# A change to a kernel

A Trainium2 kernel in raw Bass. Each change is traced through the code before it is run; then its result is given, and at the end why.

## The inputs

From the reference program:

~~~python
D_MODEL = 1024
BATCH = 1
SEQ = 256
DEPTH = 1
DEC_BATCH = 8
DEC_SEQ = 4
PAST_LEN = 2048
PAGE_SIZE = 128
POOL_WINDOWS = (2, 4, 8, 16)
POOL_GROUPS = len(POOL_WINDOWS)
POOL_GROUP_DIM = 128
POOL_DIM = POOL_GROUPS * POOL_GROUP_DIM
POOL_BUF = max(POOL_WINDOWS) - 1
N_HEADS = 8
HEAD_DK = 128
HEAD_DV = 128
QK_DIM = N_HEADS * HEAD_DK
V_DIM = N_HEADS * HEAD_DV
CONV_WIDTH = 4
CONV_DIM = 2 * QK_DIM + V_DIM
DELTA_CHUNK = 64
N_GROUPS = 4
EXPERTS_PER_GROUP = 8
N_EXPERTS = N_GROUPS * EXPERTS_PER_GROUP
TOP_K = 2
D_EXPERT = 256
IN_DIM = POOL_DIM + CONV_DIM + 2 * N_HEADS + V_DIM + 2 * D_MODEL
SPLITS = [int(s) for s in np.cumsum([POOL_DIM, CONV_DIM, N_HEADS, N_HEADS, V_DIM, D_MODEL])]
EPS = 1e-6
kernel_name = 'hybrid_pool_gdn_hmoe_step'
_drawn_inputs = setup_inputs
def setup_inputs(seed: int = 0) -> dict:
    key = jax.random.key(seed)
    ks = jax.random.split(key, 28)
    f32 = jnp.float32
    L = DEPTH
    def nrm(k, shape, scale):
        return jax.random.normal(k, shape, f32) * scale
    dt = jax.random.uniform(ks[11], (L, N_HEADS), f32, 0.001, 0.1)
    return {
        'x_prompt': nrm(ks[0], (BATCH, SEQ, D_MODEL), 1.0),
        'x_sample': nrm(ks[1], (DEC_BATCH, DEC_SEQ, D_MODEL), 1.0),
        'cache_pool': nrm(ks[2], (L, DEC_BATCH, POOL_BUF, POOL_DIM), 1.0),
        'cache_conv': nrm(ks[3], (L, DEC_BATCH, CONV_WIDTH - 1, CONV_DIM), 1.0),
        'state_delta': nrm(ks[4], (L, DEC_BATCH, N_HEADS, HEAD_DK, HEAD_DV), 0.3),
        'norm1_w': 1.0 + nrm(ks[5], (L, D_MODEL), 0.02),
        'w_in': nrm(ks[6], (L, D_MODEL, IN_DIM), D_MODEL ** -0.5),
        'w_pool': nrm(ks[7], (L, POOL_GROUPS, POOL_GROUP_DIM, POOL_GROUP_DIM), POOL_GROUP_DIM ** -0.5),
        'pool_scale': 1.0 + nrm(ks[8], (L, POOL_DIM), 0.1),
        'w_conv': nrm(ks[9], (L, CONV_WIDTH, CONV_DIM), CONV_WIDTH ** -0.5),
        'a_log': jnp.log(jax.random.uniform(ks[10], (L, N_HEADS), f32, 1.0, 16.0)),
        'dt_bias': jnp.log(jnp.expm1(dt)),
        'o_norm_w': 1.0 + nrm(ks[12], (L, HEAD_DV), 0.02),
        'w_branch_pool': nrm(ks[13], (L, POOL_DIM, D_MODEL), POOL_DIM ** -0.5),
        'w_branch_delta': nrm(ks[14], (L, V_DIM, D_MODEL), V_DIM ** -0.5),
        'w_out': nrm(ks[15], (L, D_MODEL, D_MODEL), D_MODEL ** -0.5),
        'norm2_w': 1.0 + nrm(ks[16], (L, D_MODEL), 0.02),
        'w_router_group': nrm(ks[17], (L, D_MODEL, N_GROUPS), D_MODEL ** -0.5),
        'b_router_group': nrm(ks[18], (L, N_GROUPS), 0.01),
        'w_router_expert': nrm(ks[19], (L, D_MODEL, N_GROUPS, EXPERTS_PER_GROUP), D_MODEL ** -0.5),
        'b_router_expert': nrm(ks[20], (L, N_GROUPS, EXPERTS_PER_GROUP), 0.01),
        'w_gate': nrm(ks[21], (L, N_EXPERTS, D_MODEL, D_EXPERT), D_MODEL ** -0.5),
        'w_up': nrm(ks[22], (L, N_EXPERTS, D_MODEL, D_EXPERT), D_MODEL ** -0.5),
        'w_down': nrm(ks[23], (L, N_EXPERTS, D_EXPERT, D_MODEL), D_EXPERT ** -0.5),
        'final_norm_w': 1.0 + nrm(ks[24], (D_MODEL,), 0.02),
    }
def setup_inputs(seed=0):
    import zlib
    import numpy as np
    out = dict(_drawn_inputs(seed))
    spreads = {}
    factors = {'b_router_expert': 5.374, 'final_norm_w': 2.856}
    for name, (base, spread) in spreads.items():
        noise = np.random.default_rng([zlib.crc32(name.encode()), seed]).standard_normal(out[name].shape)
        drawn = base * np.exp(spread * noise) if base else spread * noise
        out[name] = __import__('jax').numpy.asarray(drawn.astype(out[name].dtype))
    for name, factor in factors.items():
        out[name] = (out[name] * factor).astype(out[name].dtype)
    return out
~~~

## The kernel

This version passes the check below. Parts that the changes do not touch are left out, as marked.

~~~python
from contextlib import ExitStack
import concourse.bass as bass
from concourse import mybir
F32 = mybir.dt.float32
I32 = mybir.dt.int32
U32 = mybir.dt.uint32
ALU = mybir.AluOpType
ACT = mybir.ActivationFunctionType
AX = mybir.AxisListType
P = 128
D = 1024
KD = D // P
TP = 256
BD, TD = 8, 4
TS = BD * TD
# ... lines 16 to 19 left out
DK = 128
NG = 4
PBUF = 15
CW = 4
NQKV = 3 * H
POOL_C, QKV_C = 0, NG * P
AB_C = QKV_C + NQKV * P
Z_C = AB_C + 2 * H
GATE_C = Z_C + H * P
NE, NGR, EPG = 32, 4, 8
FE = 256
QE = 4
CAP = P // QE
ROUNDS = -(-T // CAP)
QUADS = NE // QE
MORE_MAX = (ROUNDS - 1) * QUADS // 2
FAR = 1.0e6
NEVER = -1.0e30
LOW = -3.0e38
RW = 8 + NE
EPS = 1e-6
SLOT = 8 * 256
RA = 6
PROJ = ([QKV_C + P * c for c in range(NQKV)] + [POOL_C + P * g for g in range(NG)]
        + [Z_C + P * h for h in range(H)] + [GATE_C + P * m for m in range(2 * KD)])
N_V, N_POOL, N_Z, N_GATE, N_PROJ = 2 * H, NQKV, NQKV + NG, NQKV + NG + H, len(PROJ)
IN_ITEMS = N_PROJ // 2
BP_ITEMS, BD_ITEMS, WO_ITEMS = 2, 4, 4
A_ITEMS = IN_ITEMS + BP_ITEMS + BD_ITEMS + WO_ITEMS
ARENA = 50560
CE = CW - 1 + TP
EW = CE + BD * (CW - 1 + TD)
PE0 = PBUF + TP
EPW = PE0 + BD * (PBUF + TD)
NACC = EW - (CW - 1)
RAWC = CE - (CW - 1)
RAWN = EW - RAWC
LEAD_GATES = 9
Z_AHEAD = 2
LATE_GATES = range(N_GATE + LEAD_GATES, N_PROJ)
TILE, HALF = 32, P // 2
BESIDE = 2
N_MERGE, N_YEV = 10, 5
GROUPS = [(c, hg) for c in range(2) for hg in range(2)]
# ... lines 64 to 70 stand in the diff
N_SLOTS = 16
WO_STEPS = [(2, None)] + [(t, j) for t in range(2) for j in range(WO_ITEMS)]
LAST_STEP = len(WO_STEPS) - 1
ORDER = (2, 0, 1)
LOGIT_BANK, RANK_BANK = {2: 6, 0: 7, 1: 6}, {2: 6, 0: 7, 1: 7}
ROW_BANK = (5, 6, 7, 2)
PIECES = [(0, 0), (1, 0), (0, 1), (1, 1), (2, None)]
NY = len(PIECES)
PEEL = 2
FIRST_TURNS, TURN = 1 + NT + 2, 1 + 2 + 1 + NT
def hybrid_step(nc, x_prompt, x_sample, cache_pool, cache_conv, state_delta, norm1_w, w_in, w_pool,
                pool_scale, w_conv, a_log, dt_bias, o_norm_w, w_branch_pool, w_branch_delta, w_out,
                norm2_w, w_router_group, b_router_group, w_router_expert, b_router_expert, w_gate,
                w_up, w_down, final_norm_w, y_prompt, y_sample, new_pool_prompt, new_conv_prompt,
                new_delta_prompt, new_pool_sample, new_conv_sample, new_delta_sample):
    x_rows = [x_prompt[0, 0:P, :], x_prompt[0, P:TP, :], x_sample.rearrange("b t d -> (b t) d")]
    y_rows = [y_prompt[0, 0:P, :], y_prompt[0, P:TP, :], y_sample.rearrange("b t d -> (b t) d")]
    def dram(name, shape, dt=F32):
        return nc.dram_tensor(name, shape, dt, kind="Internal").ap()
    def image(name):
        flat = dram(name, (8 * (16 * 2 * H * P + 16),))
        blocks = flat.rearrange("(m r) -> m r", m=8)[:, 0:16 * 2 * H * P]
        return (flat[0:P * 2 * H * P].rearrange("(p n) -> p n", p=P),
                blocks.rearrange("m (j g i) -> m j g i", j=16, g=2 * H)[:, :, :, 0:16])
    a_image, a_blocks = image("a_image")
    x_image = dram("x_image", (P, 2 * H * TILE))
    with ExitStack() as ctx:
        def sb(name, shape, dt=F32):
            return ctx.enter_context(nc.sbuf_tensor(name, shape, dt))
        def sem(name):
            return ctx.enter_context(nc.semaphore(name))
        ps = [ctx.enter_context(nc.psum_tensor(f"ps{i}", [P, 512], F32)) for i in range(8)]
        arena = sb("arena", [P, ARENA])
        class Cut:
            def __init__(self, at):
                self.at = at
            def take(self, n, parts=P):
                self.at += n
                assert self.at <= ARENA, self.at
                return arena[0:parts, self.at - n:self.at]
        slots = [arena[:, SLOT * i:SLOT * (i + 1)] for i in range(2 * RA)]
        low = Cut(RA * SLOT)
        AT = low.take(2 * H * P).rearrange("p (g i) -> p g i", i=P)
        X = low.take(2 * H * P)
        XT = low.take(2 * H * P).rearrange("p (g i) -> p g i", i=P)
# ... lines 116 to 163 left out
        lower = high.take(TILE)
# ... lines 165 to 180 left out
        kq, vnq = quads(wk.take(2 * P)), quads(wk.take(2 * P))
        vx = rb_room4.rearrange("p (b e) -> p b e", b=BD)
# ... lines 183 to 186 left out
        def by_tile(v, n):
            return v.rearrange("p (g c) -> p g c", c=n)
        Xc, Yt = by_tile(X[:, 0:2 * H * TILE], TILE), by_tile(X[:, 6 * H * TILE:8 * H * TILE], TILE)
        half = by_tile(X[:, 2 * H * TILE:6 * H * TILE], HALF)
        X64, Y64 = half[0:HALF], half[HALF:P]
        XTc = by_tile(arena[:, work0 + 256:work0 + 256 + 2 * H * TILE], TILE)
# ... lines 193 to 272 left out
        state = [v if i < 2 else (v.rearrange("p r h i -> p (r h i)") if i == 2 else v).rearrange("p (b v) -> p b v", b=BD)
                 for i, v in enumerate(homes)]
# ... lines 275 to 295 left out
        S = Sems()
# ... lines 297 to 313 left out
        def _(sp):
# ... lines 315 to 317 left out
            def diagonal_blocks():
# ... lines 319 to 325 left out
                for m in range(8):
                    to = x_image[16 * m:16 * m + 16, :].rearrange("i (g c) -> g i c", c=TILE)
# ... lines 328 to 331 left out
                sp.dma_start(X[:, 0:2 * H * TILE], x_image).then_inc(S["diag"], 16)
            for i in range(A_ITEMS):
# ... lines 334 to 349 left out
                if i == RA + 15:
                    sp.wait_ge(S["memsets"], 1)
                    sp.dma_start(x_image, X[:, 0:2 * H * TILE]).then_inc(S["diag"], 16)
# ... lines 353 to 359 left out
            def gates(q, first, u):
                sp.wait_ge(S["m_gate"], q - 1)
                for e, s in enumerate(ODD_GATES if u else EVEN_GATES):
                    part_load(q, w_gate, first + e, s)
            def ups_downs(q, first):
                sp.wait_ge(S["m_up"], q)
                for e, s in enumerate(UPS):
                    part_load(q, w_up, first + e, s)
                sp.wait_ge(S["m_dn1"], q)
                for e, s in enumerate(DOWNS):
# ... lines 370 to 372 left out
            for e, s in enumerate(EVEN_GATES):
                part_load(0, w_gate, e, s)
            sp.wait_ge(S["bd_dve"], KD)
            for e, s in enumerate(UPS):
                part_load(0, w_up, e, s)
            for e, s in enumerate(DOWNS):
# ... lines 379 to 384 left out
            for e, s in enumerate(ODD_GATES):
# ... lines 386 to 408 left out
        def _(pool):
# ... lines 410 to 435 left out
            link(nc.gpsimd.memset(lower[:, TILE // 2:TILE], 0.0))
            for q in range(7, 0, -1):
                v = lower[:, 0:TILE // 2]
                link(nc.gpsimd.affine_select(out=v, in_=v, compare_op=ALU.is_ge, fill=float(q % 2 == 0), base=-16 * q,
                                             pattern=[[0, TILE // 2]], channel_multiplier=1))
# ... lines 441 to 494 left out
            def row_masks():
                for i, v in enumerate((g_, brk, rqk[:, :, 0:H])):
# ... lines 497 to 500 left out
            def own_columns(j):
                for g in range(SET):
                    for i, c in enumerate((SET * j + g, H + SET * j + g)):
# ... lines 504 to 509 left out
            for h in range(H):
                if h >= 1:
                    pool.wait_ge(S["rows"], h)
                for j, (mask, v) in enumerate(((triU, g_[:, 0:2, h]), (ident, brk[:, 0:2, h]))):
# ... lines 514 to 521 left out
                if h == 2:
                    nc.gpsimd.memset(XT, 0.0).then_inc(S["memsets"], 1)
# ... lines 524 to 526 left out
            nc.gpsimd.memset(X[:, 2 * H * TILE:6 * H * TILE], 0.0).then_inc(S["memsets"], 1)
            pool.wait_ge(S["sub_done"], 1)
            for h in range(H):
                nc.gpsimd.tensor_tensor(state[h], state[h], eGd[:, h, :].unsqueeze(2).to_broadcast([P, BD, P]),
                                        ALU.mult).then_inc(S["sd_mul"], 1)
# ... lines 532 to 544 left out
            for n, (t, j) in enumerate(WO_STEPS):
# ... lines 546 to 560 left out
            for k in range(4):
                v = cf[:, :, k:k + 1] if k < 2 else w12[:, :, k - 2:k - 1]
                for t, m in enumerate(TILES):
# ... lines 564 to 567 left out
        def _(act):
# ... lines 569 to 581 left out
            def load_states(j):
                for h in range(SET * j, SET * j + SET):
                    act.dma_start(state[h], state_delta[0, :, h].rearrange("b k v -> k b v")).then_inc(S[f"s_in{j}"], 16)
# ... lines 585 to 714 left out
                if h == 1:
                    act.wait_ge(S["stage_out"], 16 * 2 * (1 + BD))
                    load_states(1)
            evac(N_Z + Z_AHEAD + H)
            for n in range(N_GATE + 3, N_GATE + LEAD_GATES):
                evac(n)
            def flat(v):
                return v.rearrange("p g c -> p (g c)")
            def inner_copies():
                act.wait_ge(S["merge"], 1)
                act.wait_ge(S["memsets"], 4)
                for i in range(2):
                    own = slice(TILE * i, TILE * i + TILE)
                    nc.scalar.activation(X64[own, :, own], Xc[own], ACT.Copy).then_inc(S["xt_ev"], 1)
            def y_middle():
                act.wait_ge(S["y_pe"], 2)
                for i in (3, 1):
                    own = slice(TILE * i, TILE * i + TILE)
                    nc.scalar.activation(flat(Yt[own]), ps[2][own, :], ACT.Copy).then_inc(S["y_ev"], 1)
            def y_outer():
                act.wait_ge(S["y_pe"], 3)
                nc.scalar.activation(flat(Y64[:, 0:H]), ps[2][HALF:P, :], ACT.Copy).then_inc(S["y_ev"], 1)
            def outer_back():
                act.wait_ge(S["xx_pe"], 3)
                nc.scalar.activation(XT[0:HALF, 0:H, HALF:P], by_tile(ps[3][0:HALF, :], HALF), ACT.Copy,
                                     scale=-1.0).then_inc(S["merge"], 1)
            for i, chained in enumerate((None, inner_copies, y_middle, None, y_outer, outer_back, None)):
                if i != 1 and chained:
                    chained()
                evac(LATE_GATES[i])
                if i == 1:
                    chained()
            def scan_vn(n):
                act.wait_ge(S["vn_pe"], n + 1)
                nc.scalar.activation(vn4, ps[3][:, :], ACT.Copy).then_inc(S["vn_ev"], 1)
            def o_squares(n):
                c, hg = GROUPS[n]
                act.wait_ge(S["o_pe"], n + 1)
                for i in range(SET):
                    h = SET * hg + i
                    nc.scalar.activation(oTok[:, c, h * P:(h + 1) * P], ps[4][:, P * i:P * i + P], ACT.Square,
                                         scale=rqk[:, c, h:h + 1], accum_out=oss[:, c, h:h + 1]).then_inc(S["osq"], 1)
            def o_root(n, v):
                act.wait_ge(S["o_mean"], n + 1)
# ... lines 759 to 765 stand in the diff
            for j in range(2):
                nc.scalar.activation(tmpq[:, j], oq[:, j], ACT.Square, accum_out=oss[:, 2, j:j + 1]).then_inc(S["osq"], 1)
            for n, (c, hg) in enumerate(GROUPS):
                scan_vn(n)
                if n == 0:
                    o_root(0, orr[:, 2, 0:2])
                o_squares(n)
                o_root(n + 1, orr[:, c, SET * hg:SET * hg + SET])
                if n < 2:
                    store_states(range(SET * n, SET * n + SET))
            act.wait_ge(S["s_ev"], len(GROUPS))
            act.dma_start(new_delta_prompt[0, 0].rearrange("h k v -> k h v"), St).then_inc(S["out_dma"], 16)
            act.wait_ge(S["y_done"], N_Y)
            for n in range(2):
                act.dma_start(x2[:, n, :], x_rows[n]).then_inc(S["x_in"], 16)
            for j in range(4):
                act.dma_start(x2s[TS * j:TS * j + TS, :], x_rows[2][:, 256 * j:256 * j + 256]).then_inc(S["x_in"], 16)
            def norm_rows(full_to, packed_to, w, done):
                act.dma_start(full_to, w.partition_broadcast(P)).then_inc(S[done], 16)
                for j in range(4):
                    act.dma_start(packed_to[TS * j:TS * j + TS, :],
                                  w[256 * j:256 * j + 256].partition_broadcast(TS)).then_inc(S[done], 16)
            norm_rows(n2b, n2bs, norm2_w[0], "nb_in")
            def step_square(n):
                t, j = WO_STEPS[n]
                act.wait_ge(S["wo_dve"], n + 1)
                src = x2s if t == 2 else x2[:, t, 256 * j:256 * j + 256]
                nc.scalar.activation(xgT_room[:, 256 * (n % 8):256 * (n % 8) + 256], src, ACT.Square,
                                     accum_out=oss[:, t, 0 if t == 2 else j:(0 if t == 2 else j) + 1]).then_inc(S["wo_sq"], 1)
            def flip_evac(n):
                t, j = WO_STEPS[n]
                act.wait_ge(S["h2_t"], n + 1)
                if t == 2:
                    nc.scalar.activation(h2T[:, :, TP:T].rearrange("p (g c) t -> p c g t", c=2),
                                         ps[2][:, 0:256].rearrange("p (c g t) -> p c g t", c=2, g=4), ACT.Copy).then_inc(S["h2_ev"], 1)
                else:
                    nc.scalar.activation(h2T[:, 2 * j:2 * j + 2, P * t:P * t + P],
                                         ps[2 + n % 2][:, 0:256].rearrange("p (c t) -> p c t", c=2), ACT.Copy).then_inc(S["h2_ev"], 1)
            def root(t):
                act.wait_ge(S["z_dve"], 2 * ORDER.index(t) + 1)
                nc.scalar.activation(rs1[:, t:t + 1], rs1[:, t:t + 1], ACT.Sqrt).then_inc(S["z_root"], 1)
            def scale_rows(t):
                act.wait_ge(S["z_dve"], 2 * ORDER.index(t) + 2)
                act.wait_ge(S["xp_pool"], {2: 1, 0: 5, 1: 9}[t])
# ... lines 810 to 867 left out
            for j, (t, half) in enumerate(PIECES):
                act.wait_ge(S["m_yadd"], end * (2 * NY) + (j + 1 - NY))
                src = x2s if t == 2 else x2[:, t, 512 * half:512 * half + 512]
                n = src.shape[1]
                to = lead[:, t:t + 1] if half == 0 else tail_sq[:, t:t + 1]
# ... lines 873 to 880 left out
        def _(pe):
# ... lines 882 to 924 left out
            def squares_back():
                pe.wait_ge(S["ss_sc"], 1)
                for t, m in enumerate(TILES):
# ... lines 928 to 936 left out
            for n in range(NQKV + 1):
# ... lines 938 to 957 left out
                if n == 3:
                    pe.wait_ge(S["masks"], 2)
                    pe.wait_ge(S["ab_ev"], 1)
                    for t, m in enumerate(TILES):
# ... lines 962 to 1012 left out
            QUAD = [slice(TS * g, TS * g + TS) for g in range(SET)]
            def sample_rows():
                pe.wait_ge(S["decrb"], 3)
                pe.wait_ge(S["wp_ev"], NG)
                for g, own in enumerate(QUAD):
                    mm(ps[7][own, 0:6 * TS], ones[0:TS, 0:TS], rbd[:, g].rearrange("p r j i -> p (r j i)"), start=True, stop=True)
                for h in range(H):
                    j, g = divmod(h, SET)
                    at = 6 * TS + 2 * TS * j
                    last = mm(ps[7][QUAD[g], at:at + 2 * TS].rearrange("p (r t) -> p r t", r=2), qkvT[:, H + h, TP:T],
                              qkvT[:, h:h + H + 1:H, TP:T], start=True, stop=True)
                last.then_inc(S["dec_pe"], 1)
            def sample_tiles(n, at, w, left, right):
                pe.wait_ge(S["decdve"], n)
                for j in range(2):
                    for g, own in enumerate(QUAD):
                        last = mm(ps[7][own, at + w * j:at + w * j + w], left[own, j, :], right(own, j), start=True, stop=True)
                last.then_inc(S["dec_pe"], 1)
            def state_products(j):
                pe.wait_ge(S["newp_ev"], 2)
                pe.wait_ge(S["zb"], j + 1)
                pe.wait_ge(S[f"s_in{j}"], 16 * SET)
                for i in range(2):
                    for b_ in range(BD):
                        for g, own in enumerate(QUAD):
                            at = 2 * P * i + P * j
                            last = mm(ps[2][own, at:at + P], zb[:, g, i, TS * b_:TS * b_ + TS], state[SET * j + g][:, b_, :],
                                      start=(b_ == 0), stop=(b_ == BD - 1))
                last.then_inc(S["sd_pe"], 1)
            def sample_flips():
                pe.wait_ge(S["decdve"], 5)
                for i, c in enumerate((2 * H, H)):
                    for h in range(H):
                        j, g = divmod(h, SET)
                        at = 2 * P * i + P * j
                        last = mm(ps[7][QUAD[g], at:at + P], qkvT[:, c + h, TP:T], ident, start=True, stop=True)
                last.then_inc(S["dec_pe"], 1)
            pe.wait_ge(S["silu"], 3 * NQKV)
            for h in range(H):
                proj(N_Z + Z_AHEAD + h)
                prep(h)
                if h == 0:
                    sample_rows()
                if h == 2:
                    sample_tiles(2, 0, TS, Nq, lambda own, j: ident[own, own])
                if h == 3:
                    sample_tiles(3, 2 * TS, TS, tq, lambda own, j: Nq[own, j, :])
                if h == 4:
                    sample_tiles(4, 0, TS, IAq, lambda own, j: N2q[own, j, :])
                    state_products(0)
                if h == 5:
                    sample_flips()
            proj(N_Z + Z_AHEAD + H)
            state_products(1)
            for n in range(N_GATE + 3, N_GATE + LEAD_GATES):
                proj(n)
                if n == N_GATE + 3:
                    sample_tiles(7, 0, P, TTq, lambda own, j: Rq[own, j, :])
                if n == N_GATE + 4:
                    sample_tiles(8, 2 * P, P, aqq, lambda own, j: vnq[own, j, :])
            TILES_AT = [slice(TILE * i, TILE * i + TILE) for i in range(4)]
            def share(k):
# ... lines 1075 to 1089 stand in the diff
                if k == BESIDE:
                    pe.wait_ge(S["diag"], 16 * 19)
                    pe.wait_ge(S["prep_done"], H)
                for g in share(k):
                    for own in TILES_AT:
                        last = mm(ps[3][own, TILE * g:TILE * g + TILE], AT[own, g, own], Xc[own, g, :], start=True, stop=True)
                if k == KD - 1:
                    last.then_inc(S["y_pe"], 1)
            def inner_xx(k):
                if k == BESIDE:
                    pe.wait_ge(S["y_ev"], 1)
                    pe.wait_ge(S["xt_ev"], 1)
                for g in share(k):
                    for own in TILES_AT:
                        last = mm(ps[4][own, TILE * g:TILE * g + TILE], XTc[own, g, :], Yt[own, g, :], start=True, stop=True)
                if k == KD - 1:
                    last.then_inc(S["xx_pe"], 1)
# ... lines 1107 to 1112 stand in the diff
                                  Xc[TILES_AT[a], g, :], start=True, stop=True)
                if k == KD - 1:
                    last.then_inc(S["y_pe"], 1)
            def middle_xx(k):
# ... lines 1117 to 1133 stand in the diff
                              start=True, stop=True)
                if k == KD - 1:
                    last.then_inc(S["y_pe"], 1)
            def outer_xx(k):
                if k == BESIDE:
                    pe.wait_ge(S["merge"], 8)
                    pe.wait_ge(S["y_ev"], N_YEV)
                for g in share(k):
                    last = mm(ps[3 + g // H][0:HALF, HALF * (g % H):HALF * (g % H) + HALF], Y64[:, g, :], XT[HALF:P, g, HALF:P],
                              start=True, stop=True)
                if k == KD - 1:
# ... lines 1145 to 1152 stand in the diff
                pe.wait_ge(S["R_done"], n)
                for i, h in heads:
                    last = flip(ps[2][:, P * i:P * i + P], qkvT[:, 2 * H + h, P * c:P * c + P], P)
                last.then_inc(S["v_pe"], 1)
                pe.wait_ge(S["kd_done"], n)
                for i, h in heads:
                    last = flip(ps[5][:, P * i:P * i + P], qkvT[:, H + h, P * c:P * c + P], P)
                last.then_inc(S["k_pe"], 1)
                if c == 1:
                    pe.wait_ge(S["s_ev"], hg + 1)
                    for i, h in heads:
                        last = mm(ps[0][:, P * i:P * i + P], qkvT[:, H + h, P:TP], St[:, h, :], start=True, stop=True)
                    last.then_inc(S["ks_pe"], 1)
            def scan_b(n):
                c, hg = GROUPS[n]
                pe.wait_ge(S["R_done"], n + 1)
                pe.wait_ge(S["vn_ev"], n)
                if n == 0:
                    pe.wait_ge(S["merge"], N_MERGE)
                for i in range(SET):
                    last = mm(ps[3][:, P * i:P * i + P], XT[:, 2 * (SET * hg + i) + c, :], R4[:, P * i:P * i + P], start=True, stop=True)
                last.then_inc(S["vn_pe"], 1)
            def scan_c(n):
                c, hg = GROUPS[n]
                pe.wait_ge(S["vn_ev"], n + 1)
                pe.wait_ge(S["on"], n + 1 if n else 0)
                for i in range(SET):
                    h = SET * hg + i
                    o = ps[4][:, P * i:P * i + P]
                    if c == 1:
                        mm(o, qkvT[:, h, P:TP], St[:, h, :], start=True, stop=False)
                    last = mm(o, aqT[:, 2 * h + c, :], vn4[:, P * i:P * i + P], start=(c == 0), stop=True)
# ... lines 1185 to 1191 stand in the diff
                    last = mm(ps[6][:, P * i:P * i + P], kd4[:, P * i:P * i + P], vn4[:, P * i:P * i + P], start=True, stop=True)
                last.then_inc(S["s_pe"], 1)
            def sample_out():
                pe.wait_ge(S["on"], 1)
                for j in range(2):
                    last = flip(ps[7][:, P * j:P * j + P], oq[:, j], P)
                last.then_inc(S["ot_pe"], 1)
            def scan_out(n):
                c, hg = GROUPS[n]
                pe.wait_ge(S["on"], n + 2)
                pe.wait_ge(S["y_done"], n + 1)
                for i in range(SET):
                    h = SET * hg + i
                    last = flip(ps[7][:, P * i:P * i + P], oTok[:, c, h * P:(h + 1) * P], P)
                last.then_inc(S["ot_pe"], 1)
            def ring_wait(item):
                pe.wait_ge(ring_in[item % RA], 16 * (item // RA + 1))
            def branch_pool(d):
                item = IN_ITEMS + d // 4
                if d % 4 == 0:
                    ring_wait(item)
                if d >= 1:
                    pe.wait_ge(S["bp_dve"], d if d < 4 else d - 1)
                w = slots[item % RA].rearrange("p (k n) -> p k n", k=NG)
                for k in range(NG):
                    last = mm(ps[BP_BANK[d]][:, 0:T], w[:, k, P * (d % 4):P * (d % 4) + P], ypT[:, k, :],
                              start=(k == 0), stop=(k == NG - 1))
                last.then_inc(S["bp_pe"], 1)
            pe.wait_ge(S["proj_free"], free[N_PROJ - 1])
            scan_a(0)
            scan_b(0)
            branch_pool(0)
            scan_c(0)
            scan_a(1)
            scan_b(1)
            branch_pool(1)
            scan_c(1)
            scan_a(2)
            branch_pool(2)
            scan_b(2)
            sample_out()
            scan_c(2)
            scan_a(3)
            branch_pool(3)
            scan_b(3)
            scan_out(0)
            scan_c(3)
            scan_out(1)
            branch_pool(4)
            scan_out(2)
            branch_pool(5)
            branch_pool(6)
            scan_out(3)
            branch_pool(7)
            pe.wait_ge(S["y_done"], N_Y)
            for d in range(KD):
                item = IN_ITEMS + BP_ITEMS + d // 2
                if d % 2 == 0:
                    ring_wait(item)
                if d >= 2:
                    pe.wait_ge(S["bd_dve"], d - 1)
                w = slots[item % RA].rearrange("p (k n) -> p k n", k=KD)
                for k in range(KD):
                    last = mm(ps[2 + d % 2][:, 0:T], w[:, k, P * (d % 2):P * (d % 2) + P], zT[:, k, :],
                              start=(k == 0), stop=(k == KD - 1))
                last.then_inc(S["bd_pe"], 1)
            pe.wait_ge(S["bd_dve"], KD)
            pe.wait_ge(S["cols"], 1)
            pe.wait_ge(S["bd_dve"], KD + 1)
            def wo_half(n, ks):
                t, j = WO_STEPS[n]
                bank = ps[4 + n % 2]
                for k in ks:
                    if t == 2:
                        for q in range(WO_ITEMS):
                            w = slots[(A_ITEMS - WO_ITEMS + q) % RA].rearrange("p (k n) -> p k n", k=KD)
# ... lines 1268 to 1391 left out
            def spot_rows():
                for k in range(4):
                    pe.wait_ge(S["spots"], k + 1)
                    for t, m in enumerate(TILES):
# ... lines 1396 to 1398 left out
            def quad_products(i, u, final=False):
# ... lines 1400 to 1424 left out
                for half in range(2):
                    for c in range(2):
                        for e in range(QE):
                            w = slots[DOWNS[e]].rearrange("p (c n) -> p c n", c=2)
                            last = mm(ps[5 + half][CAP * e:CAP * e + CAP, :], actT[u][:, c, CAP * e:CAP * e + CAP],
                                      w[:, c, 512 * half:512 * half + 512], start=(c == 0), stop=(c == 1))
                    last.then_inc(S[f"m_dn{half}"], 1)
                pe.wait_ge(S["m_back"], q + 1)
                pe.wait_ge(S["m_dnA"], q + 1)
                for j, (t, half) in enumerate(PIECES):
# ... lines 1435 to 1442 left out
                    else:
                        last = mm(bank[:, :], back[:, P * t:P * t + P], dn[:, 512 * half:512 * half + 512],
# ... lines 1445 to 1459 left out
        def _(dve):
# ... lines 1461 to 1517 left out
            for n in range(NQKV):
# ... lines 1519 to 1522 left out
                if n == 3:
                    dve.wait_ge(S["pe_ab"], 2)
                    for t, m in enumerate(TILES):
# ... lines 1526 to 1552 left out
                if n == 5:
                    dve.wait_ge(S["pe_G"], 1)
                    dve.wait_ge(S["g_done"], 1)
                    for t, m in enumerate(TILES):
# ... lines 1557 to 1563 left out
                if n == N_V + 3:
                    dve.wait_ge(S["ssd"], 5)
                    for t, m in enumerate(TILES):
# ... lines 1567 to 1574 left out
                if n == N_V + 5:
# ... lines 1576 to 1584 left out
                    for i, v in enumerate((Gc, rk, rq, beta, nber, kds)):
# ... lines 1586 to 1613 left out
            def prep(h):
# ... lines 1615 to 1619 left out
                for c in range(2):
                    dve.wait_ge(S["expd"], 3 * h + c + 2)
                    for j, to in enumerate((aqT, AT)):
                        ins = V.scalar_tensor_tensor(to[:, 2 * h + c, :], products[:, TP * c + P * j:TP * c + P * j + P],
                                                     rqk[:, c, H + h:H + h + 1], Dt[:, P * c:P * c + P], ALU.mult, ALU.mult)
                link(ins)
                v = AT[:, 2 * h:2 * h + 2, :]
                link(V.tensor_tensor(v, v, rows[:, TP:2 * TP].rearrange("p (c t) -> p c t", c=2), ALU.mult))
                V.tensor_tensor(qkvT[:, h, P:TP], qkvT[:, h, P:TP], egq, ALU.mult).then_inc(S["prep_done"], 1)
            def over_sets(v):
                return v.unsqueeze(1).to_broadcast([P, 2, v.shape[1]])
            s_rows = ps[7][:, 0:6 * TS].rearrange("p (r j t) -> p r j t", r=3, j=2)
            s_qk = ps[7][:, 6 * TS:10 * TS].rearrange("p (j r t) -> p j r t", j=2, r=2)
            def sample_decay():
                dve.wait_ge(S["dec_pe"], 1)
                link(V.tensor_tensor(Dq, s_rows[:, 0], spread(Gc4, P, TS), ALU.subtract))
                V.tensor_scalar(Dq, Dq, 0.0, None, ALU.min).then_inc(S["decdve"], 1)
            def sample_masked():
                dve.wait_ge(S["dec_act"], 1)
                link(V.tensor_tensor(Dq, Dq, over_sets(causal4), ALU.mult))
                link(V.tensor_tensor(Dq, Dq, spread(rk4, P, TS), ALU.mult))
                link(V.tensor_tensor(aqq, s_qk[:, :, 0, :], Dq, ALU.mult))
                link(V.tensor_tensor(aqq, aqq, s_rows[:, 2], ALU.mult))
                link(V.tensor_tensor(Nq, s_qk[:, :, 1, :], Dq, ALU.mult))
                link(V.tensor_tensor(Nq, Nq, s_rows[:, 1], ALU.mult))
                V.tensor_tensor(Nq, Nq, over_sets(strict4), ALU.mult).then_inc(S["decdve"], 1)
            def sample_inverse(step):
                dve.wait_ge(S["dec_pe"], step + 2)
                here = quads(ps[7][:, 2 * TS * (step % 2):2 * TS * (step % 2) + 2 * TS])
                if step == 0:
                    link(V.tensor_copy(tq, here))
                    V.tensor_tensor(IAq, over_sets(eye4), tq, ALU.subtract).then_inc(S["decdve"], 1)
                if step == 1:
                    V.tensor_copy(N2q, here).then_inc(S["decdve"], 1)
                if step == 2:
                    link(V.tensor_tensor(Nq, over_sets(eye4), Nq, ALU.subtract))
                    V.tensor_tensor(TTq, Nq, here, ALU.add).then_inc(S["decdve"], 1)
            def sample_keys():
                dve.wait_ge(S["dec_pe"], 5)
                link(V.tensor_tensor(Rq, quads(ps[7][:, 0:2 * P]), spread(beta4, P, P), ALU.mult))
                V.tensor_tensor(kq, quads(ps[7][:, 2 * P:4 * P]), spread(kds4, P, P), ALU.mult).then_inc(S["decdve"], 1)
            def sample_values():
                dve.wait_ge(S["sd_pe"], 2)
                link(V.tensor_tensor(tmpq, quads(ps[2][:, 2 * P:4 * P]), spread(nber4, P, P), ALU.mult))
                link(V.tensor_tensor(oq, quads(ps[2][:, 0:2 * P]), spread(qs4, P, P), ALU.mult))
                V.tensor_tensor(Rq, Rq, tmpq, ALU.add).then_inc(S["decdve"], 1)
                dve.wait_ge(S["dec_pe"], 6)
# ... lines 1667 to 1685 stand in the diff
            for h in range(H):
                prep(h)
                if h == 0:
                    sample_decay()
                if h == 1:
                    sample_masked()
                if 2 <= h <= 4:
                    sample_inverse(h - 2)
                if h == 5:
                    sample_keys()
            sample_values()
            spread_v(0)
            dve.wait_ge(S["diag"], 16 * 10)
            dve.wait_ge(S["memsets"], 1 + 1)
            link(V.tensor_scalar(And, And, -1.0, None, ALU.mult))
            xd = Xd.rearrange("p (i c) -> p i c", i=16)
            an = And.rearrange("p (j i) -> p j i", i=16)
            for i in range(1, 16):
                pr = prod[:, 0:i * i].rearrange("p (c j) -> p c j", j=i)
                link(V.tensor_tensor(pr, xd[:, 0:i, 0:i].rearrange("p j c -> p c j"),
                                     an[:, 0:i, i].unsqueeze(1).to_broadcast([P, i, i]), ALU.mult))
                ins = V.tensor_reduce(xd[:, i, 0:i], pr, AX.X, ALU.add)
                if i < 15:
                    link(ins)
            ins.then_inc(S["sub_done"], 1)
            sample_output()
            def tiles_flipped():
                dve.wait_ge(S["diag"], 16 * 19)
                V.transpose(XTc.rearrange("p g c -> p (g c)"), X[:, 0:2 * H * TILE]).then_inc(S["xt_ev"], 1)
            def inner_merge():
                dve.wait_ge(S["y_pe"], 1)
                V.tensor_tensor(Yt, by_tile(ps[3][:, :], TILE), lower.unsqueeze(1).to_broadcast([P, 2 * H, TILE]),
                                ALU.mult).then_inc(S["y_ev"], 1)
# ... lines 1719 to 1724 stand in the diff
                    own = slice(TILE * i, TILE * i + TILE)
                    V.transpose(XT[own, :, own], Xc[own]).then_inc(S["merge"], 1)
            def negated(to, src):
                V.tensor_scalar(to, src, -1.0, None, ALU.mult).then_inc(S["merge"], 1)
            def middle_merge():
                dve.wait_ge(S["xx_pe"], 2)
# ... lines 1731 to 1753 stand in the diff
                c, hg = GROUPS[n]
                own = slice(SET * hg, SET * hg + SET)
                dve.wait_ge(S["v_pe"], n + 1)
                dve.wait_ge(S["vn_pe"], n)
                ins = V.tensor_tensor(by_head(R4), by_head(ps[2][:, :]), spread(beta[:, c, own], P, P), ALU.mult)
                if c == 1:
                    link(ins)
                    dve.wait_ge(S["ks_pe"], hg + 1)
                    for i in range(SET):
                        at = slice(P * i, P * i + P)
                        ins = V.scalar_tensor_tensor(R4[:, at], ps[0][:, at], nber[:, c, SET * hg + i:SET * hg + i + 1], R4[:, at],
                                                     ALU.mult, ALU.add)
                ins.then_inc(S["R_done"], 1)
            def scan_kd(n):
                c, hg = GROUPS[n]
                own = slice(SET * hg, SET * hg + SET)
                dve.wait_ge(S["k_pe"], n + 1)
                dve.wait_ge(S["s_pe"], n)
                V.tensor_tensor(by_head(kd4), by_head(ps[5][:, :]), spread(kds[:, c, own], P, P), ALU.mult).then_inc(S["kd_done"], 1)
            def scan_s(n):
                c, hg = GROUPS[n]
                dve.wait_ge(S["s_pe"], n + 1)
                if c == 0:
                    ins = V.tensor_copy(St[:, SET * hg:SET * hg + SET, :], by_head(ps[6][:, :]))
                else:
                    for i in range(SET):
                        h = SET * hg + i
                        ins = V.scalar_tensor_tensor(St[:, h, :], St[:, h, :], eGl[:, 1, h:h + 1], ps[6][:, P * i:P * i + P],
                                                     ALU.mult, ALU.add)
                ins.then_inc(S["s_ev"], 1)
            def o_mean(n, squares, to, src):
                dve.wait_ge(S["osq"], squares)
                V.tensor_scalar(to, src, 1.0 / P, EPS, ALU.mult, ALU.add).then_inc(S["o_mean"], 1)
            def scan_mean(n):
                c, hg = GROUPS[n]
                own = slice(SET * hg, SET * hg + SET)
                o_mean(n + 1, 2 + SET * (n + 1), orr[:, c, own], oss[:, c, own])
            def scan_norm(n):
                c, hg = GROUPS[n]
                own = slice(SET * hg, SET * hg + SET)
                dve.wait_ge(S["o_root"], n + 2)
                link(V.reciprocal(orr[:, c, own], orr[:, c, own]))
                link(V.tensor_tensor(orr[:, c, own], orr[:, c, own], rqk[:, c, own], ALU.mult))
                v = by_head(oTok[:, c, 4 * P * hg:4 * P * hg + 4 * P])
# ... lines 1798 to 1813 left out
            dve.wait_ge(S["merge"], N_MERGE)
            dve.wait_ge(S["proj_free"], free[N_PROJ - 1])
            dve.wait_ge(S["sdn_pe"], len(UNITS))
# ... lines 1817 to 1967 left out
            def quad_acts(i, u, final=False):
# ... lines 1969 to 1985 left out
                for j, (t, half) in enumerate(PIECES):
                    bank = ps[4 if (NY * u + j) % 2 else 7]
                    dve.wait_ge(S["m_y"], q * NY + (j + 1))
                    v = x2s if t == 2 else x2[:, t, 512 * half:512 * half + 512]
# ... lines 1990 to 2034 left out
def kernel(**inputs):
# ... lines 2036 to 2045 left out
    for i, shape in enumerate(_OUTS):
# ... lines 2047 to 2050 left out
~~~

## The check

Each version is built for the chip and then run in the instruction-level simulator with its race detector on. The run must end, and the outputs must be finite and agree with the reference within bounds. A version can fail by a data race, a semaphore race, a deadlock, NaN or inf, wrong values, a read of memory that it has not written, or a refusal by the build. The simulator fills memory that was never written with NaN and refuses most reads of bytes that still belong to an earlier tile.

## Change 1, to the kernel above

~~~diff
--- before.py
+++ after.py
@@ -64,7 +64,9 @@
 N_Y = len(GROUPS) + 1
 BP_BANK = [1 if d < 4 else d % 2 for d in range(KD)]
 SET = 4
-UNITS = [(j, p, half) for j in range(2) for p in range(2) for half in range(2)]
+UNITS = [(j, half) for j in range(2) for half in range(2)]
+UNIT_BANKS = ((6, 7, 2, 5), (6, 7, 5, 3), (6, 7, 5, 4), (6, 7, 2, 5))
+UNIT_AT = {0: 0, 1: 1, 2: 2, 5: 3}
 DIAG_AT = (N_GATE + 2) // 2 + RA - 1
 EVEN_GATES, ODD_GATES = (8, 9, 11, 12), (2, 3, 4, 5)
 UPS, DOWNS = (13, 14, 15, 6), (7, 10, 0, 1)
@@ -759,7 +761,7 @@
                 nc.scalar.activation(v, v, ACT.Sqrt).then_inc(S["o_root"], 1)
             def store_states(heads):
                 for h in heads:
-                    act.wait_ge(S["sdn_dve"], 4 * (h // 2) + 4)
+                    act.wait_ge(S["sdn_dve"], 8 * (h // SET) + 8)
                     act.dma_start(new_delta_sample[0, :, h].rearrange("b k v -> k b v"), state[h]).then_inc(S["sd_out"], 16)
             nc.scalar.activation(t4[:, 0, 0:1], t4[:, 0, 0:1], ACT.Sqrt)
             act.wait_ge(S["decdve"], 9)
@@ -1075,15 +1077,14 @@
                 at = [2 * H * (k + i - BESIDE) // (KD - BESIDE) for i in range(2)]
                 return range(at[0], at[1])
             def state_unit(u):
-                j, p, half = UNITS[u]
+                j, half = UNITS[u]
                 pe.wait_ge(S["vx_done"], j + 1)
                 if u == 0:
                     pe.wait_ge(S["decdve"], 9)
                 else:
-                    pe.wait_ge(S["sdn_dve"], 2 * u)
-                for i in range(2):
-                    own = QUAD[2 * p + i]
-                    last = mm(ps[6 + i][:, :], kq[own, j, :], vx[own, 4 * half:4 * half + 4, :].rearrange("p b e -> p (b e)"),
+                    pe.wait_ge(S["sdn_dve"], SET * u)
+                for g, own in enumerate(QUAD):
+                    last = mm(ps[UNIT_BANKS[u][g]][:, :], kq[own, j, :], vx[own, 4 * half:4 * half + 4, :].rearrange("p b e -> p (b e)"),
                               start=True, stop=True)
                 last.then_inc(S["sdn_pe"], 1)
             def inner_y(k):
@@ -1107,6 +1108,7 @@
             def middle_y(k):
                 if k == BESIDE:
                     pe.wait_ge(S["merge"], 1)
+                    pe.wait_ge(S["sdn_dve"], SET)
                 for g in share(k):
                     for a, b_ in ((0, 1), (2, 3)):
                         last = mm(ps[2][TILES_AT[b_], TILE * g:TILE * g + TILE], AT[TILES_AT[a], g, TILES_AT[b_]],
@@ -1117,17 +1119,19 @@
                 if k == BESIDE:
                     pe.wait_ge(S["y_ev"], 3)
                     pe.wait_ge(S["merge"], 5)
+                    pe.wait_ge(S["sdn_dve"], 2 * SET)
                 for g in share(k):
                     for a, b_ in ((0, 1), (2, 3)):
                         own = TILES_AT[b_]
-                        mm(ps[4][TILES_AT[a], TILE * g:TILE * g + TILE], Yt[own, g, :], XT[own, g, own], start=True, stop=True)
+                        mm(ps[2][TILES_AT[a], TILE * g:TILE * g + TILE], Yt[own, g, :], XT[own, g, own], start=True, stop=True)
                     own = TILES_AT[1]
                     last = mm(ps[3][own, TILE * g:TILE * g + TILE], XT[own, g, own], Yt[own, g, :], start=True, stop=True)
                 if k == KD - 1:
                     last.then_inc(S["xx_pe"], 1)
             def outer_y(k):
                 if k == BESIDE:
-                    pe.wait_ge(S["merge"], 6)
+                    pe.wait_ge(S["merge"], 8)
+                    pe.wait_ge(S["sdn_dve"], 3 * SET)
                     pe.wait_ge(S["xt_ev"], 3)
                 for g in share(k):
                     last = mm(ps[(2, 5)[g // H]][HALF:P, HALF * (g % H):HALF * (g % H) + HALF], AT[0:HALF, g, HALF:P], X64[:, g, :],
@@ -1145,8 +1149,8 @@
                     last.then_inc(S["xx_pe"], 1)
             for i, chained in enumerate((inner_y, inner_xx, middle_y, middle_xx, outer_y, outer_xx, None)):
                 proj(LATE_GATES[i], chained)
-                state_unit(i)
-            state_unit(len(UNITS) - 1)
+                if i in UNIT_AT:
+                    state_unit(UNIT_AT[i])
             def scan_a(n):
                 c, hg = GROUPS[n]
                 heads = list(enumerate(range(SET * hg, SET * hg + SET)))
@@ -1185,7 +1189,7 @@
                 last.then_inc(S["o_pe"], 1)
                 pe.wait_ge(S["kd_done"], n + 1)
                 if n == 0:
-                    pe.wait_ge(S["sdn_dve"], 2 * len(UNITS))
+                    pe.wait_ge(S["sdn_dve"], SET * len(UNITS))
                 else:
                     pe.wait_ge(S["s_ev"], n)
                 for i in range(SET):
@@ -1667,19 +1671,19 @@
                 last_as(V.tensor_copy(vnq, quads(ps[7][:, 0:2 * P])), "decdve", 8)
             def spread_v(j):
                 if j >= 1:
-                    dve.wait_ge(S["sdn_pe"], 4 * j)
+                    dve.wait_ge(S["sdn_pe"], 2 * j)
                 V.tensor_tensor(vx, vnq[:, j, :].unsqueeze(1).to_broadcast([P, BD, P]), spread(bmask4, P, P),
                                 ALU.mult).then_inc(S["vx_done"], 1)
             def sample_output():
                 dve.wait_ge(S["dec_pe"], 7)
                 V.tensor_tensor(oq, oq, quads(ps[7][:, 2 * P:4 * P]), ALU.add).then_inc(S["decdve"], 1)
             def state_adds(u):
-                j, p, half = UNITS[u]
-                dve.wait_ge(S["sd_mul"], SET * j + 2 * p + 2)
+                j, half = UNITS[u]
                 dve.wait_ge(S["sdn_pe"], u + 1)
-                for i in range(2):
-                    v = state[SET * j + 2 * p + i][:, 4 * half:4 * half + 4, :].rearrange("p b e -> p (b e)")
-                    V.tensor_tensor(v, v, ps[6 + i][:, :], ALU.add).then_inc(S["sdn_dve"], 1)
+                for g in range(SET):
+                    dve.wait_ge(S["sd_mul"], SET * j + g + 1)
+                    v = state[SET * j + g][:, 4 * half:4 * half + 4, :].rearrange("p b e -> p (b e)")
+                    V.tensor_tensor(v, v, ps[UNIT_BANKS[u][g]][:, :], ALU.add).then_inc(S["sdn_dve"], 1)
             dve.wait_ge(S["silu"], 3 * NQKV)
             dve.wait_ge(S["small_ev"], 4)
             dve.wait_ge(S["wp_pe"], NG)
@@ -1719,6 +1723,8 @@
                 state_adds(0)
                 dve.wait_ge(S["xx_pe"], 1)
                 V.tensor_tensor(Xc, Xc, by_tile(ps[4][:, :], TILE), ALU.subtract).then_inc(S["merge"], 1)
+                spread_v(1)
+                state_adds(1)
                 dve.wait_ge(S["memsets"], 4)
                 dve.wait_ge(S["merge"], 1)
                 for i in (3, 1, 2, 0):
@@ -1731,23 +1737,18 @@
                 negated(X64[TILE:HALF, :, 0:TILE], by_tile(ps[3][TILE:HALF, :], TILE))
                 for i in (2, 0):
                     own = slice(TILE * i, TILE * i + TILE)
-                    negated(XT[own, :, TILE * i + TILE:TILE * i + 2 * TILE], by_tile(ps[4][own, :], TILE))
+                    negated(XT[own, :, TILE * i + TILE:TILE * i + 2 * TILE], by_tile(ps[2][own, :], TILE))
             def outer_merge():
                 dve.wait_ge(S["y_pe"], 3)
                 V.tensor_copy(Y64[:, H:2 * H].rearrange("p g c -> p (g c)"), ps[5][HALF:P, :]).then_inc(S["y_ev"], 1)
-                state_adds(4)
                 dve.wait_ge(S["xx_pe"], 3)
                 negated(XT[0:HALF, H:2 * H, HALF:P], by_tile(ps[4][0:HALF, :], HALF))
             tiles_flipped()
             inner_merge()
-            state_adds(1)
             state_adds(2)
             middle_merge()
+            outer_merge()
             state_adds(3)
-            spread_v(1)
-            outer_merge()
-            for u in range(5, len(UNITS)):
-                state_adds(u)
             def by_head(v):
                 return v.rearrange("p (h e) -> p h e", h=SET)
             def scan_r(n):
~~~

### Trace

1. The hunks in order.
 - Constants: `UNITS` shrinks from 8 to 4 `(j, half)` pairs. `UNIT_BANKS` gives four PSUM banks per unit. `UNIT_AT` places units 0, 1, 2, 3 after late gates 0, 1, 2, 5.
 - ACT `store_states`: the `sdn_dve` threshold becomes 8 or 16.
 - PE `state_unit`: four products per unit, into `ps[UNIT_BANKS[u][g]]`, waiting for `SET * u`.
 - PE `middle_y`, `middle_xx`, `outer_y`: added waits of 4, 8, 12 on `sdn_dve`. The XT products move from `ps[4]` to `ps[2]`, and `outer_y` waits for `merge` 8.
 - PE loop: units follow `UNIT_AT`, and the trailing unit goes.
 - PE `scan_c`: the threshold is `SET * len(UNITS)` = 16.
 - DVE `spread_v`, `state_adds`: new counts and banks, with a `sd_mul` wait per head.
 - DVE order: `spread_v(1)` and `state_adds(1)` move into `inner_merge`, `state_adds(2)` goes before `middle_merge`, and `state_adds(3)` goes after `outer_merge`.

2. Counts. Each `state_adds(u)` makes four increments, so `sdn_dve` reads 4, 8, 12, 16 after units 0 to 3. Heads 0 to 3 are finished by units 0 and 1 (j = 0, both halves), at 8. Heads 4 to 7 are finished at 16. `8 * (h // SET) + 8` gives 8 for h = 3 and 16 for h = 4, so the stores are covered. `sd_mul` for j = 1, g = 3 is 8, which equals the H = 8 pool multiplies.

3. Does the moved `spread_v(1)` overwrite `vx` under a PE read? It waits for `sdn_pe` 2, after units 0 and 1, the only j = 0 readers. Unit 2 waits for `vx_done` 2. The count closes it in both directions.

4. Is there a wait cycle? In `inner_merge` DVE waits for `sdn_pe` 1 and `xx_pe` 1, makes `merge` 1, then waits for `sdn_pe` 2. PE reaches unit 1 after gate 1, needing `y_ev` 1, `xt_ev` 1 and `sdn_dve` 4, all made earlier by DVE. ACT evacuates gate 1 before `inner_copies`, whose `merge` 1 also precedes the DVE wait. Unit 2 needs `sdn_dve` 8, made before the `merge` 2 to 5 transposes. `state_adds(2)` waits for `sdn_pe` 3, which PE issues before `middle_xx`. `outer_y` needs 12 and `merge` 8, both from DVE before `outer_merge`. Unit 3 needs only 12. No cycle appears in the printed waits.

5. Banks for units 0 to 2.
 - Unit 0 takes 6, 7, 2, 5. The `decdve` 9 wait follows DVE's reads of `ps[2]` in `sample_values` and of `ps[7]` in `sample_output`. Earlier users of `ps[5]` are in left-out lines.
 - Unit 1 takes 6, 7, 5, 3. `sdn_dve` 4 frees the first three. `ps[3]` held `inner_y`, and PE had waited for `y_ev` 1.
 - `middle_y` writes `ps[2]` after `sdn_dve` 4, so unit 0's data has been read.
 - Unit 2 takes 6, 7, 5, 4 after `sdn_dve` 8. The read of `ps[4]` made `merge` 1, earlier on DVE and complete by its increment.
 These are ordered as far as printed.

6. The XT products in `ps[2]`. `middle_y` used partition tiles 1 and 3, and ACT's two copies bring `y_ev` to 3, which `middle_xx` awaits. The new products use tiles 0 and 2, and `negated(... ps[2][own, :])` reads exactly those with i = 2, 0. `merge` counts 1 + 4 + 1 + 2 = 8 there. `outer_y` then writes `ps[2]` at partitions 64 to 127, in the bank whose tile 2 was read for `merge`, and it now waits for 8. A threshold above 6 is needed, and 8 meets it. `ps[3]` in `middle_xx` follows `sdn_dve` 8, and `ps[5]` in `outer_y` follows 12. `outer_xx` writes `ps[4]` after that same 12.

7. Unit 3 comes after `outer_xx` and uses `(6, 7, 2, 5)`. Its writes of `ps[2]` and `ps[5]` follow the `y_ev` 5 wait in `outer_xx`, so ACT's and DVE's reads of outer Y are complete. Its writes are ordered after earlier readers.

8. Who next overwrites unit 3's banks? After it PE runs `proj(LATE_GATES[6], None)`, then `pe.wait_ge(S["proj_free"], free[N_PROJ - 1])`, then `scan_a(0)`. That begins `pe.wait_ge(S["R_done"], n)` with n = 0, which is satisfied at once. It then flips V into `ps[2][:, P * i:P * i + P]` for i = 0 to 3, the whole 2 KiB bank. `pe.wait_ge(S["kd_done"], n)` with 0 is empty as well, and K goes into `ps[5]`.

9. Who reads those banks? `state_adds(3)` waits for `sdn_pe` 4 and four `sd_mul` values, then runs `V.tensor_tensor(v, v, ps[UNIT_BANKS[u][g]][:, :], ALU.add)` on banks 6, 7, 2, 5 in turn. Banks 2 and 5 are read third and fourth, and their increments bring `sdn_dve` to 15 and 16. The first PE wait for 16 is in `scan_c(0)`, after `scan_a(0)`, `scan_b(0)` and `branch_pool(0)`. It guards `ps[6]`, too late for banks 2 and 5.

10. Could another wait imply it? `scan_b(0)` waits for `R_done` 1, which DVE makes after `state_adds(3)`, but it comes after both flips and itself depends on `v_pe` 1. PE's last `sdn_dve` wait before the flips is 12, in unit 3. The `proj_free` wait concerns the last gate. In the printed ACT loop the evacuation `evac(LATE_GATES[6])` follows `outer_back`, which awaits `xx_pe` 3 and no `sdn_dve`. The body of `evac` is left out. DVE itself waits for that `proj_free` value after its merges, which fits ACT as the maker. No printed edge leads from the DVE reads of unit 3 to PE.

11. Does the old layout explain the missing wait? Its units used only `ps[6]` and `ps[7]`. `scan_a(0)` touched 2 and 5, already released by `y_ev`. The wait in `scan_c(0)` protected bank 6, and `on` protected bank 7. Moving unit 3 into 2 and 5 adds readers that the empty `R_done` and `kd_done` waits do not cover.

12. The last projection may give DVE time, but time is not order. DVE may also still be held by `sd_mul` 8 from the slower pool multiplies. The Trainium skill's PSUM page says engines must be semaphore-guarded by bank and quadrant, and that the hardware neither arbitrates nor stalls. Here a TensorE write and a VectorE read share all four quadrants of a bank.

13. Forecast: no cycle, missing writer or wrong count precedes this. The missing edge exists on every schedule, between `state_adds(3)` reading `ps[2]` and `ps[5]` and the flips of `scan_a(0)` overwriting them. The race detector should report it first. Wrong states would be a consequence only if the overlap really happened.

Verdict before the run: it fails with a data race (chance of passing: 9 in 100).

### Result

The version failed with a data race.

~~~text
PsumBankConflict: PSUM bank conflict (core 0): PE WRITE(ps2) and the earlier DVE READ(ps2) both use PSUM bank 2, partitions 0-31, and nothing orders them: the earlier instruction is DVE instruction #350 and engine PE is only synchronized with DVE instructions through #346.
Prior Instruction I-5284 : DVE TensorTensor wait:S[sd_mul]>=7 out=[dt.float32@arena_set+45231:[[50560, 128], [1, 512]]] in=[dt.float32@arena_set+45231:[[50560, 128], [1, 512]], dt.float32@ps2_set:[[512, 128], [1, 512]]] op=AluOpType.add  update:S[sdn_dve]++1
Current Instruction I-2746 :  PE Matmult wait:S[R_done]>=0 out=[dt.float32@ps2_set:[[512, 128], [1, 128]]] in=[dt.float32@arena_set+49199:[[50560, 128], [1, 128]], dt.float32@arena_set+31488:[[50560, 128], [1, 128]]] start_tensor_calc=True stop_tensor_calc=True is_transpose=True tile_size=(128, 128) tile_position=(0, 0) 
~~~

## Trying a fix

Steps 8 to 10 found this. DVE #350, waiting for `sd_mul` 7, is unit 3's g = 2 read of `ps[2]`; I-2746 is the first V flip of `scan_a(0)`, its `R_done` wait 0. PE must hold `sdn_dve` 16 before those flips, which also covers `ps[5]`.

~~~diff
--- before.py
+++ after.py
@@ -1223,4 +1223,5 @@
                 last.then_inc(S["bp_pe"], 1)
             pe.wait_ge(S["proj_free"], free[N_PROJ - 1])
+            pe.wait_ge(S["sdn_dve"], SET * len(UNITS))
             scan_a(0)
             scan_b(0)
~~~

The count 16 is made by the last read of `state_adds(3)`, so both flips follow the reads of `ps[2]` and `ps[5]`. No cycle is added in the printed code: those reads need `sdn_pe` 4 and `sd_mul` 8, and PE issues unit 3 earlier. The later wait in `scan_c(0)` becomes redundant but harmless. The remaining risk is a second fault beyond this point, such as reuse of a bank or buffer in left-out lines. Chance of passing: 86 in 100.

The patched version passed the check.

The run confirms that the patched version has no fault left that the check finds; it was not run on a chip. The patch cures the fault: the V flips and the K flips now follow the four adds. Of the order it adds, the last add before the V flips is not needed: the V flips need only 15, so a wait for 15 before them and 16 before the K flips would also do.

## Why change 1 failed

The deciding rule, from the message and the Trainium skill's PSUM page, is that two engines on one bank and quadrant must be ordered. Before the change the units used only `ps[6]` and `ps[7]`, and the wait in `scan_c(0)` preceded their reuse. That page measures wrong reads and error 1004 on collision, so on a chip the run goes wrong when the two meet; a flip that lands before the read also destroys the products that DVE has yet to add.

The trace in hindsight. Steps 8 to 10 decided it. Step 11 is incomplete rather than false in "`on` protected bank 7": the `scan_c(0)` wait, 2 * 8 = 16 in the old code, stands before `sample_out` on PE, so it already covered bank 7 as well as bank 6, whatever `on` adds; the line that makes `on` 1 is not printed. Step 10 left the body of `evac` open; the message settles that `proj_free` brings PE no knowledge of #350. Step 5 left earlier users of `ps[5]` open; the patched version, which keeps the banks, shows no fault there in the simulator. Step 13 is too narrow in "only if the overlap really happened": a flip that lands wholly before the read gives wrong states without any overlap in time.

To carry over. When work is moved into other PSUM banks, find in each new bank and quadrant the other engines' last use before the moved work and their next use after it, and check that a chain of waits orders each pair; a wait for `n` is empty on the first trip, and a wait placed for the old banks may come too late.
